# A change to a kernel

A Trainium2 kernel in raw Bass. Each change is traced through the code before it is run; then its result is given, and at the end why.

## The inputs

From the reference program:

~~~python
D_MODEL = 2048
BATCH = 1
SEQ = 256
DEPTH = 1
MIX_WIDTH = D_MODEL
ATTN_WIDTH = MIX_WIDTH // 2
SSM_WIDTH = MIX_WIDTH - ATTN_WIDTH
ATTN_HEAD_DIM = 128
ATTN_HEADS = ATTN_WIDTH // ATTN_HEAD_DIM
MOBA_BLOCK = 256
MOBA_TOPK = 3
Q_CHUNK = 32
SSM_HEAD_DIM = 64
SSM_HEADS = SSM_WIDTH // SSM_HEAD_DIM
SSM_GROUPS = 2
SSM_HEADS_PER_GROUP = SSM_HEADS // SSM_GROUPS
SSM_STATE = 128
SSM_CONV = 4
SSD_CHUNK = 128
XBC_WIDTH = SSM_WIDTH + 2 * SSM_GROUPS * SSM_STATE
IN_COLS = 3 * ATTN_WIDTH + SSM_WIDTH + XBC_WIDTH + SSM_HEADS
SPLIT_POINTS = (ATTN_WIDTH, 2 * ATTN_WIDTH, 3 * ATTN_WIDTH,
                3 * ATTN_WIDTH + SSM_WIDTH, 3 * ATTN_WIDTH + SSM_WIDTH + XBC_WIDTH)
D_FF = 5632
FFN_CONV = 3
EPS = 1e-6
N_META = 16
CONV_W = D_MODEL // 2
N_CONV_GROUPS = 16
CONV_K = 3
RWKV_W = D_MODEL // 2
HEAD_N = 64
N_RWKV_HEADS = RWKV_W // HEAD_N
DECAY_LORA = 96
AAA_LORA = 96
GATE_LORA = 256
FFN_K = 3
RMS_EPS = 1e-6
GN_EPS = 64e-5
DECAY_SCALE = math.exp(-0.5)
def setup_inputs(seed=0):
    out = dict(first_inputs(seed))
    for name, value in second_inputs(seed + 1).items():
        if name != "x":
            out[name + "_2"] = value
    return out
def setup_inputs(seed=0):
    import zlib
    import numpy as np
    out = dict(_drawn_inputs(seed))
    spreads = {}
    factors = {'q_norm_w': 8.0,
     'k_norm_w': 8.0,
     'ssm_norm_w': 3.129,
     'norm2_w': 3.046,
     'ffn_conv_b': 3.011,
     'w_decay_up_2': 126.365,
     'a_up_2': 4.12,
     'a0_2': 3.118,
     'k_k_2': 200.0,
     'k_a_2': 8.184,
     'ln_x_w_2': 200.0,
     'ln_x_b_2': 200.0,
     'meta_tokens_2': 3.142,
     'g_pre_mix_2': 4.021,
     'r_k_2': 7.415,
     'g_post_mix_2': 7.663,
     'g_pre_ffn_2': 5.379,
     'g_post_ffn_2': 7.916,
     'w0_2': 8.0}
    for name, (base, spread) in spreads.items():
        noise = np.random.default_rng([zlib.crc32(name.encode()), seed]).standard_normal(out[name].shape)
        drawn = base * np.exp(spread * noise) if base else spread * noise
        out[name] = __import__('jax').numpy.asarray(drawn.astype(out[name].dtype))
    for name, factor in factors.items():
        out[name] = (out[name] * factor).astype(out[name].dtype)
    return out
~~~

## The kernel

This version passes the check below. Parts that the changes do not touch are left out, as marked.

~~~python
import math
from contextlib import ExitStack
import concourse.bass as bass
from concourse import mybir
ALU = mybir.AluOpType
ACT = mybir.ActivationFunctionType
F32 = mybir.dt.float32
F32R = mybir.dt.float32r
AX_X = mybir.AxisListType.X
P = 128
BIG = 1.0e30
class Semaphores:
# ... lines 13 to 21 left out
    def at(self, name, again=0):
        return self.sem, again * len(self.names) + (self.start + self.names.index(name) + 1)
# ... lines 24 to 37 left out
):
# ... lines 39 to 75 left out
    S = Semaphores(nc)
    landed = [S[f"raw_landed_{j}"] for j in range(NSLOT)]
    rw_pe = [Tally(S[f"rw_tensor_{x}"], "scores l2 l2t tbt l4 l4t p2m l8 p3m ta p4m tk lp pn tv tm akv "
                                        "tr tb um step0 step1 step2") for x in range(2)]
# ... lines 80 to 94 left out
        before = int(name[1]) if what in ("sq", "add", "ss") else HI_NORMS.index(name)
# ... lines 96 to 111 left out
        at = sum(r[1] for r in rows)
# ... lines 113 to 228 left out
    for at, names in enumerate((("l2", "l2t", "l4", "l4t"), ("l8", "lp", "pn", "tt"))):
# ... lines 230 to 292 left out
        table, ends, at, want = [], [], 0, 0
# ... lines 294 to 341 left out
    with nc.Block() as block:
# ... lines 343 to 569 left out
        def _(act):
# ... lines 571 to 897 left out
            hi_group(u + 16)
            low_out(Z_B, c_a0, 8)
            def kk_square(q):
                act.wait_ge(S["kk_scaled"], 2 * q + 2)
                act.activation(scratch(q), M["kk_cur"][:], ACT.Square).then_inc(S["kk_sq"], 1)
            def kk_root(q):
                act.wait_ge(S["kk_max"], q + 1)
                act.activation(scratch(q), scratch(q), ACT.Ln).then_inc(S["kk_root"], 1)
                act.wait_ge(S["kk_root"], 2 * q + 1)
                act.activation(scratch(q), scratch(q), ACT.Exp, scale=-0.5) \
                    .then_inc(S["kk_root"], 1)
            uc = u + 20
            uo = stream.unit0["out2"]
            def decay_exp(dst, src, t, sign):
                act.activation(Z[:, dst, t], Z[:, src, t], ACT.Exp, scale=sign * DECAY) \
                    .then_inc(S["decay_exp"], 1)
            first, others = slice(0, 2), slice(2, RW)
            kk_square(0)
            act.wait_ge(S["decay_prev"], 1)
            decay_exp(Z_A, Z_A, first, -1)
            decay_exp(Z_K, Z_R, first, 1)
            decay_exp(Z_R, Z_R, first, -1)
            hi(uc, 0)
            kk_root(0)
            hi(uc + 1, 1)
            act.dma_start(M["w_low"][:], g_up_2.rearrange("(a p) n -> p a n", p=P)) \
                .then_inc(S["low_landed"], 16)
            act.wait_ge(S["decay_prev"], 2)
            decay_exp(Z_A, Z_A, others, -1)
            hi(uc + 2, 2)
            decay_exp(Z_K, Z_R, others, 1)
            hi(uc + 3, 3)
            decay_exp(Z_R, Z_R, others, -1)
            for n in range(4, BEFORE_LOOP):
                hi(uc + n, n % 4)
            now = [0]
            def until(slot):
                while now[0] < slot:
                    yield
            def gn_square(q):
                act.wait_ge(S["gn_centred"], q + 1)
                act.activation(M["t2"][:], heads(Z_A, q), ACT.Square).then_inc(S["gn_sq"], 1)
            def gn_root(q):
                act.wait_ge(S["gn_used"], q + 1)
                act.activation(M["t2"][:], M["t2"][:], ACT.Ln).then_inc(S["gn_root"], 1)
                act.wait_ge(S["gn_root"], 2 * q + 1)
                act.activation(M["t2"][:], M["t2"][:], ACT.Exp, scale=-0.5) \
                    .then_inc(S["gn_root"], 1)
            def kk_roots():
                for q in range(1, 4):
                    yield from until(K_SQUARE[q])
                    kk_square(q)
                    yield from until(K_ROOT[q])
                    kk_root(q)
            def gn_roots():
                for q in range(3):
                    yield from until(G_BEGIN[q] + 2)
                    gn_square(q)
                    yield from until(G_ROOT[q])
                    gn_root(q)
            def conv_hi(tiles):
                y = y_conv(tiles.start, tiles.stop - tiles.start)
                act.activation(MIX_HI[:, tiles], y[:, :, TC3], ACT.Copy) \
                    .then_inc(S["mix_hi"], 1)
            def first_conv_hi():
                yield from until(LAST_UNIT_0 + 1)
                act.wait_ge(S["cv_done"], 2)
                act.wait_ge(S["unit_used"], uo - 3)
                conv_hi(slice(0, 4))
            side = [kk_roots(), gn_roots(), first_conv_hi()]
            def serve():
                for n, s in HI_SLOT.items():
                    if s == now[0]:
                        hi(uc + n, n % 4)
                for steps in side:
                    next(steps, None)
                now[0] += 1
            def stage(x, i, st):
                pe_at, dve_at, done_at = rw_pe[x].at, rw_dve[x].at, S[f"rw_scalar_{x}"]
                if st == 1:
# ... lines 978 to 983 stand in the diff
                    act.wait_ge(*dve_at("p2", i))
                    act.activation(M["l4"][0:RB], four(4, 0), ACT.Copy).then_inc(done_at, 1)
                elif st == 3:
                    act.wait_ge(*dve_at("p3", i))
                    act.activation(M["l8"][0:RB], four(4, 0), ACT.Copy).then_inc(done_at, 1)
                    act.activation(M["rhs"][0:RB, :, 0:64],
                                   psum[0:RB, 4, 256:512].rearrange("p (h k) -> p h k", k=64),
                                   ACT.Copy).then_inc(done_at, 1)
# ... lines 992 to 997 stand in the diff
                    act.wait_ge(*dve_at("t", i))
                    act.activation(M["rhs"][0:RB, :, 64:P],
                                   psum[0:RB, 4, P:P + 256].rearrange("p (h k) -> p h k", k=64),
                                   ACT.Copy).then_inc(done_at, 1)
# ... lines 1002 to 1008 stand in the diff
            assert now[0] == N_SLOT
            for n, s in HI_SLOT.items():
                if s >= N_SLOT:
                    hi(uc + n, n % 4)
            act.wait_ge(S["cv_done"], 4)
            conv_hi(slice(4, 8))
            hi(uo + 4, 0)
            hi(uo + 5, 1)
            gn_square(3)
            hi(uo + 6, 2)
            hi(uo + 7, 3)
            act.wait_ge(S["gn_done"], 3)
            act.activation(MIX_HI[:, 8:14], Z[:, Z_A, 0:6, PAD + T0 - LEAD:RT], ACT.Copy) \
                .then_inc(S["mix_hi"], 1)
            hi(uo + 8, 0)
            hi(uo + 9, 1)
            gn_root(3)
            hi(uo + 10, 2)
            hi(uo + 11, 3)
            hi_group(uo + 12)
            act.wait_ge(S["gn_done"], 4)
            act.activation(MIX_HI[:, 14:16], Z[:, Z_A, 6:8, PAD + T0 - LEAD:RT], ACT.Copy) \
                .then_inc(S["mix_hi"], 1)
            go = stream.group0["out2"]
            hi_group(uo + 16)
            for d in range(8):
                if d < 7:
                    hi(uo + 20 + 2 * d, 2 * d % 4)
                    hi(uo + 21 + 2 * d, (2 * d + 1) % 4)
                if d == 1:
                    act.activation(head_par[:, 3:4], ones[:, 0:1], ACT.Sqrt) \
                        .then_inc(S["root_table"], 1)
                mixed, sq, n = M["mixed"], M["squares2"], T3
                if d % 2 == 0 and d < 6:
                    continue
                if d == 7:
                    act.wait_ge(S["last_column"], 2)
                    act.activation(sq[:, 6, 0:n], mixed[:, 14, TC3], ACT.Square) \
                        .then_inc(S["mix_sq"], 1)
                    hi(uo + 34, 2)
                    act.wait_ge(S["evicted"], go + 16)
                    act.activation(sq[:, 7, 0:n], mixed[:, 15, TC3], ACT.Square) \
                        .then_inc(S["mix_sq"], 1)
                    continue
                act.wait_ge(S["evicted"], go + 9 + d)
                if d < 6:
                    t = slice(2 * d - 2, 2 * d + 2)
                    half = sq[:, 0:4, 0:n] if d == 1 else sq[:, 4:8, 0:n]
                    if d == 5:
                        act.wait_ge(S["mix_add"], 1)
                else:
                    t = slice(2 * d, 2 * d + 2)
                    half = sq[:, 2 * d - 8:2 * d - 6, 0:n]
                    act.wait_ge(S["mix_add"], 2)
                act.activation(half, mixed[:, t, TC3], ACT.Square).then_inc(S["mix_sq"], 1)
                act.wait_ge(S["mix_sq"], (d + 1) // 2 if d < 6 else d - 2)
                for k in range(t.start, t.stop):
                    act.activation(mixed[:, k, TC3], mixed[:, k, TC3], ACT.Identity,
                                   scale=col(c_postmix + k)).then_inc(S["mix_scaled"], 1)
            act.wait_ge(*norm_at("n3", "ss", 1))
            act.wait_ge(S["root_table"], 2)
            act.activation(rstd[:, 0:T3], psum[:, 7, 0:T3], ACT.Sqrt, scale=1.0 / D,
                           bias=head_par[:, 5:6]).then_inc(S["post_norm"], 1)
            act.wait_ge(S["mix_sq"], 6)
            for k in (14, 15):
                act.activation(M["mixed"][:, k, TC3], M["mixed"][:, k, TC3], ACT.Identity,
                               scale=col(c_postmix + k)).then_inc(S["mix_scaled"], 1)
            hi(uo + 35, 3)
            u = stream.unit0["ffn2"]
            def tiles_hi(g):
                for k in range(4 * g, 4 * g + 4):
                    act.wait_ge(S["post"], 4 + g if g else k + 1)
                    act.activation(MIX_HI[:, k], resid[:, k, TC3], ACT.Identity,
                                   scale=col(c_preffn + k)).then_inc(S["norm_hi"], 1)
            def pre_square(j):
                if j >= 2:
                    act.wait_ge(S["pre_add"], j - 1)
                half = M["squares2"][:, 0:4] if j == 0 else M["squares2"][:, 4:8]
                if j == 0:
                    act.wait_ge(*norm_at("n3", "ss", 1))
# ... lines 1089 to 1108 left out
        def _(dve):
# ... lines 1110 to 1877 left out
                    yield from until(GE[f"c{q}"] + 1)
                    dve.wait_ge(S["evicted"], gc + LOOP_IN2.index(f"c{q}") + 1)
                    dve.tensor_tensor(gate_c[:, :, TCS], gate_c[:, :, TCS], over(rstd[:, TCS], 1, 2),
                                      ALU.mult).then_inc(S["cv_step"], 1)
                    yield from until(GE[f"h{q}"] + 1)
                    dve.wait_ge(S["evicted"], gc + LOOP_IN2.index(f"h{q}") + 1)
                    yield from conv_taps(q)
            def y_of(q):
                return heads(Z_A, q)[:, :, PAD:RT]
            def gn_centre(q):
                b = 2 if q < 3 else 4
                dve.wait_ge(S["gn_mean"], q + 1)
                dve.scalar_tensor_tensor(out=y_of(q), in0=psum[:, b:b + 2, 0:T2], scalar=-1.0 / 64,
                                         in1=y_of(q), op0=ALU.mult, op1=ALU.add) \
                    .then_inc(S["gn_centred"], 1)
            def gn_variance(q):
                b = 2 if q < 3 else 4
                dve.wait_ge(S["gn_ss"], q + 1)
                dve.tensor_scalar(M["t2"][:], psum[:, b:b + 2, 0:RT], 1.0 / 64, GN_EPS, ALU.mult,
                                  ALU.add).then_inc(S["gn_used"], 1)
            def gn_scale(q):
                dve.wait_ge(S["gn_root"], 2 * q + 2)
                link(dve.tensor_tensor(heads(Z_A, q), heads(Z_A, q), M["t2"][:], ALU.mult))
                yield
                for j in (2 * q, 2 * q + 1):
                    y = Z[:, Z_A, j]
                    link(dve.tensor_scalar(y, y, col(c_lnw + j), col(c_lnb + j), ALU.mult, ALU.add))
                yield
                dve.wait_ge(S["bonus_made"], q + 1)
                link(dve.tensor_tensor(y_of(q), y_of(q), bonus[:, 2 * q:2 * q + 2, PAD:RT], ALU.add))
            def gn_gate(q):
                b = 2 if q < 2 else 6
                dve.wait_ge(S["gate_made"], q + 1)
                dve.tensor_tensor(y_of(q), y_of(q), psum[:, b:b + 2, 0:T2], ALU.mult) \
                    .then_inc(S["gn_done"], 1)
            def group_norms():
                for q in range(3):
                    yield from until(G_BEGIN[q] + 1)
                    gn_centre(q)
                    yield from until(G_BEGIN[q] + 3)
                    gn_variance(q)
                    yield from until(G_ROOT[q] + 1)
                    yield from gn_scale(q)
                    yield
                    if q < 2:
                        gn_gate(q)
            def conv_lo(n, tiles):
                dve.wait_ge(S["mix_hi"], 4 + n)
                y = y_conv(tiles.start, tiles.stop - tiles.start)
                dve.tensor_tensor(MIX_LO[:, tiles], y[:, :, TC3],
                                  MIX_HI[:, tiles].bitcast(F32), ALU.subtract) \
                    .then_inc(S["mix_lo"], 1)
            def first_conv_lo():
                yield from until(LAST_UNIT_0 + 2)
                conv_lo(0, slice(0, 4))
            side = [scan_inputs(), convs(), group_norms(), first_conv_lo()]
            def serve():
                for n, s in LO_SLOT.items():
                    if s == now[0]:
                        lo(uc + n, n % 4)
                if now[0] in GROUP_END and now[0] >= PRE:
                    leave_loop(GROUP_END.index(now[0]))
                for steps in side:
                    for _ in range(3 if now[0] < PRE else 2):
                        next(steps, None)
                if now[0] in GROUP_END and now[0] < PRE:
                    leave_loop(GROUP_END.index(now[0]))
                now[0] += 1
            def stage(x, i, st):
                q, tt = 2 * (i // 3) + x, i % 3
                pe_at, own_at, done_at = rw_pe[x].at, rw_dve[x].at, S[f"rw_vector_{x}"]
                state = M[STATE[x]]
                steps = psum[:, STEP_BANK:STEP_BANK + 3]
                if st == 0:
                    if tt == 0:
                        if i:
                            dve.wait_ge(S[f"rw_end_{x}"], i)
                        dve.memset(state[:], 0.0).then_inc(S[f"rw_s_{x}"], 1)
                    dve.wait_ge(*pe_at("scores", i))
                    masked(x, "ldt", 5, AT_LT, "m_ldt", 0)
# ... lines 1958 to 1963 stand in the diff
                    dve.tensor_tensor(M["p"][0:RB], M["ldt"][0:RB], over(M["ident32"][0:RB], 1, 4),
                                      ALU.add).then_inc(done_at, 1)
                elif st == 1:
                    dve.wait_ge(*pe_at("l2t", i))
                    dve.tensor_copy(M["l2"][0:RB], four(4, 0)).then_inc(done_at, 1)
                elif st == 2:
                    dve.wait_ge(*pe_at("p2m", i))
                    dve.tensor_copy(M["l4t"][0:RB], four(4, P)).then_inc(done_at, 1)
                    dve.tensor_tensor(M["p"][0:RB], four(4, 2 * P), M["p"][0:RB], ALU.add) \
                        .then_inc(done_at, 1)
                elif st == 3:
                    dve.wait_ge(*pe_at("ta", i))
                    dve.wait_ge(*own_at("p2", i))
                    dve.tensor_tensor(M["p"][0:RB], four(4, P), M["p"][0:RB], ALU.add) \
                        .then_inc(done_at, 1)
                elif st == 4:
                    dve.wait_ge(*pe_at("tk", i))
                    dve.wait_ge(*own_at("p3", i))
                    dve.tensor_tensor(M["p"][0:RB], four(4, 0), M["p"][0:RB], ALU.add) \
                        .then_inc(done_at, 1)
                    dve.tensor_copy(M["kv_tok"][0:RB, 0], psum[0:RB, 4, P:P + 256]) \
                        .then_inc(done_at, 1)
                elif st == 5:
                    dve.wait_ge(*pe_at("tv", i))
                    dve.tensor_copy(M["lp"][0:RB], four(4, 0)).then_inc(done_at, 1)
                elif st == 6:
                    dve.wait_ge(*pe_at("akv", i))
                    dve.wait_ge(*rw_act[x].at("pn", i))
                    dve.tensor_tensor(M["tt"][0:RB], four(4, 0), M["pn"][0:RB], ALU.add) \
                        .then_inc(done_at, 1)
                elif st == 7:
                    dve.wait_ge(*pe_at("tb", i))
                    dve.tensor_copy(M["trb"][0:RB], psum[0:RB, 5, 0:AT_TB + 256]) \
                        .then_inc(done_at, 1)
                elif st == 8:
                    dve.wait_ge(*pe_at("um", i))
                    dve.tensor_tensor(
                        ru[:].rearrange("k p (c t) -> k p c t", t=RC),
                        steps[:, :, AT_RU:AT_RU + 64].rearrange("k c (p t) -> k p c t", p=2),
                        heads(Z_R, q)[:, :, RB * tt:RB * tt + RB].rearrange(
                            "k p (c t) -> k p c t", t=RC), ALU.add).then_inc(done_at, 1)
                    dve.tensor_tensor(
                        mt[:], steps[:, :, AT_MT:AT_MT + 128].rearrange("k c (p j) -> k c p j", p=2),
                        over(over(M["ident64"][:], 1, 2), 1, 3), ALU.add).then_inc(done_at, 1)
                else:
                    c = st - 9
                    dve.wait_ge(*pe_at(f"step{c}", i))
                    w = M["wc"][:, 2 * q:2 * q + 2, 3 * tt + c:3 * tt + c + 1]
                    dve.tensor_tensor(
                        state[:],
                        steps[:, c, AT_ST:AT_ST + 128].rearrange("k (p j) -> k p j", p=2),
                        w.to_broadcast([P, 2, 64]), ALU.mult).then_inc(S[f"rw_s_{x}"], 1)
                    if c == 2:
                        dve.tensor_copy(
                            heads(Z_A, q)[:, :, RB * tt:RB * tt + RB].rearrange(
                                "k p (c t) -> k p c t", t=RC),
                            steps[:, :, AT_Y:AT_Y + 64].rearrange("k c (p t) -> k p c t", p=2)) \
                            .then_inc(S[f"rw_end_{x}"], 1)
# ... lines 2022 to 2028 stand in the diff
            assert now[0] == N_SLOT
            for steps in side:
                at_once(steps)
            for n, s in LO_SLOT.items():
                if s >= N_SLOT:
                    lo(uc + n, n % 4)
            mixed = M["mixed"]
            u, g0 = stream.unit0["out2"], stream.group0["out2"]
            conv_lo(1, slice(4, 8))
            gn_centre(3)
            gn_gate(2)
            def out_half(n, next_units):
                i, b = divmod(n, 2)
                leave(u + 4 * i + 3 + b, (g0 + n) % 2, mixed[:, 2 * n:2 * n + 2, TC3], T3,
                      how="copied")
                for k in range(2):
                    lo(next_units + k, 2 * b + k)
            def mixed_lo(n, tiles):
                dve.wait_ge(S["mix_hi"], 4 + n)
                dve.tensor_tensor(MIX_LO[:, 8 + tiles.start:8 + tiles.stop],
                                  Z[:, Z_A, tiles, PAD + T0 - LEAD:RT],
                                  MIX_HI[:, 8 + tiles.start:8 + tiles.stop].bitcast(F32),
                                  ALU.subtract).then_inc(S["mix_lo"], 1)
            out_half(0, u + 4)
            out_half(1, u + 6)
            gn_variance(3)
            mixed_lo(2, slice(0, 6))
            out_half(2, u + 8)
            out_half(3, u + 10)
            at_once(gn_scale(3))
            gn_gate(3)
            out_half(4, u + 12)
            out_half(5, u + 14)
            mixed_lo(3, slice(6, 8))
            out_half(6, u + 16)
            out_half(7, u + 18)
            with dve.Fori(0, 3) as i:
                for b in range(2):
                    leave(u + 4 * i + (18 + 2 * b), (g0 + b) % 2,
                          mixed[:, bass.ds(4 * i + 2 * b, 2), TC3], T3, how="added")
                    for k in range(2):
                        lo(u + 4 * i + (20 + 2 * b + k), 2 * b + k)
            leave(u + 30, g0 % 2, mixed[:, 12:14, TC3], T3, how="added")
            lo(stream.unit0["ffn2"], 0)
            lo(stream.unit0["ffn2"] + 1, 1)
            dve.wait_ge(S["root_table"], 1)
            dve.memset(head_par[:, 5:6], EPS).then_inc(S["root_table"], 1)
            last = 2 * ((g0 + 1) % 2)
            dve.wait_ge(S["last_column"], 1)
            dve.tensor_tensor(mixed[:, 14, TC3], psum[:, last, 0:T3], mixed[:, 14, TC3], ALU.add) \
                .then_inc(S["last_column"], 1)
            dve.wait_ge(S["unit_used"], u + 32)
            dve.tensor_tensor(mixed[:, 15, TC3], psum[:, last + 1, 0:T3], mixed[:, 15, TC3],
                              ALU.add).then_inc(S["evicted"], 1)
            u = stream.unit0["ffn2"]
            lo(u + 2, 2)
            dve.wait_ge(S["post_norm"], 1)
            dve.reciprocal(rstd[:, 0:T3], rstd[:, 0:T3]).then_inc(S["post_norm"], 1)
            dve.wait_ge(S["post_norm"], 2)
            sq = M["squares2"]
            def scaled(g):
                dve.wait_ge(S["mix_scaled"], 4 * g + 4)
                m = mixed[:, 4 * g:4 * g + 4, TC3]
                link(dve.tensor_tensor(m, m, over(rstd[:, 0:T3], 1, 4), ALU.mult))
            def tile_post(k):
                dve.wait_ge(S["mix_scaled"], k + 1)
                m = mixed[:, k, TC3]
                link(dve.tensor_tensor(m, m, rstd[:, 0:T3], ALU.mult))
                dve.tensor_tensor(resid[:, k, TC3], resid[:, k, TC3], m, ALU.add) \
                    .then_inc(S["post"], 1)
            def added(g):
                t = slice(4 * g, 4 * g + 4)
                dve.tensor_tensor(resid[:, t, TC3], resid[:, t, TC3], mixed[:, t, TC3], ALU.add) \
                    .then_inc(S["post"], 1)
            def tiles_lo(g):
                norm_lo("n4", c_preffn, TC3, range(4 * g, 4 * g + 4))
            def pre_add(j):
                dve.wait_ge(S["pre_sq"], j + 1)
                if j > 1:
                    dve.wait_ge(S["pre_add"], j - 1)
# ... lines 2109 to 2138 left out
        def _(pe):
# ... lines 2140 to 2666 left out
            def early(x, i, st, j):
# ... lines 2668 to 2670 left out
                if st == 0:
# ... lines 2672 to 2694 left out
                elif st == 1:
                    pe.wait_ge(*dve_at("rkt", i))
                    if together:
                        pe.wait_ge(*rw_dve[1 - x].at("t", j))
                        pe.wait_ge(*rw_act[1 - x].at("rhs_v", j))
                    each_tile(done, M["ldt"], tile_of("ld"), 4, 0)
                    each_tile(done, M["ld"], tile_of("ldt"), 4, P)
                    turned(done, q, tt, Z_B, 7, 0)
                elif st == 2:
                    pe.wait_ge(*act_at("l2t_out", i))
                    pe.wait_ge(*dve_at("l2_out", i))
                    each_tile(done, M["l2t"], tile_of("l2"), 4, 0)
                    each_tile(done, M["l2"], tile_of("l2t"), 4, P)
                    each_tile(done, M["l2"], tile_of("p"), 4, 2 * P)
                elif st == 3:
                    pe.wait_ge(*act_at("l4_out", i))
                    pe.wait_ge(*dve_at("p2", i))
                    each_tile(done, M["l4t"], tile_of("l4"), 4, 0)
                    each_tile(done, M["l4"], tile_of("p"), 4, P)
                    turned(done, q, tt, Z_A, 4, 256)
                elif st == 4:
                    pe.wait_ge(*act_at("rhs_a", i))
                    pe.wait_ge(*dve_at("p3", i))
                    each_tile(done, M["l8"], tile_of("p"), 4, 0)
                    turned(done, q, tt, Z_K, 4, P)
                else:
                    pe.wait_ge(*dve_at("kv_k", i))
                    if tt == 0:
                        pe.wait_ge(S["v_made"], 2 * q + 2)
                    each_tile(done, M["lo"], tile_of("p"), 4, 0)
                    each_tile(done, M["p"], lambda s, h: M["ident32"][s], 4, P)
                    turned(done, q, tt, Z_V, 4, 256)
            def late(x, i, st, j):
                q, tt = 2 * (i // 3) + x, i % 3
                dve_at, act_at, done = rw_dve[x].at, rw_act[x].at, S[f"rw_tensor_{x}"]
                together = 0 <= j < 6
                if st == 6:
                    pe.wait_ge(*dve_at("lp", i))
                    pe.wait_ge(*act_at("kv_v", i))
                    each_tile(done, M["lp"], tile_of("pn"), 4, 0)
                    each_tile(done, M["akt"], lambda s, h: kv[s, 1, 64 * h:64 * h + 64], 4, P, 64)
                elif st == 7:
                    pe.wait_ge(*dve_at("t", i))
                    if together:
                        pe.wait_ge(*rw_dve[1 - x].at("rkt", j))
                    each_tile(done, M["tt"], tile_of(RBT[x]), 5, 0)
                    each_tile(done, M["tt"], lambda s, h: b_tok[s, 64 * h:64 * h + 64], 5, AT_TB, 64)
                elif st == 8:
                    pe.wait_ge(*dve_at("trb", i))
                    pe.wait_ge(*act_at("rhs_v", i))
                    if together:
                        pe.wait_ge(*rw_act[1 - x].at("b_tok", j))
                    by_head(rhs_part(0), t_rbt, AT_RU, RC, True, True)
                    by_head(rhs_part(0), t_b, AT_MT, 64, False, True).then_inc(done, 1)
                else:
                    c, state = st - 9, M[STATE[x]]
                    if c == 0:
                        pe.wait_ge(*dve_at("mt", i))
                        by_head(t_b, rhs_part(1), AT_ST, 64)
                        by_head(tok(kv, 0), tok(kv, 1), AT_ST, 64)
                    pe.wait_ge(S[f"rw_s_{x}"], 10 * (i // 3) + 1 + 3 * tt + c)
                    if c == 2:
                        by_head(rhs_part(1), t_rbt, AT_Y, RC, chunks=(1,))
                        by_head(tok(kv, 1), tile_of(RKT[x]), AT_Y, RC, chunks=(1,))
                    for p in range(2):
                        for e in range(2):
                            at = AT_Y + RC * p
                            pe.matmul(psum[halfp[e], STEP_BANK + c, at:at + RC], state[halfp[e], p],
                                      ru[halfp[e], p, RC * c:RC * c + RC], start=False, stop=True,
                                      skip_group_check=True)
                    for p in range(2):
                        for e in range(2):
                            at = AT_ST + 64 * p
                            mm = pe.matmul(psum[halfp[e], STEP_BANK + c, at:at + 64],
                                           mt[halfp[e], c, p], state[halfp[e], p], start=False,
                                           stop=True, skip_group_check=True)
                    mm.then_inc(done, 1)
                    if c == 1:
                        by_head(rhs_part(1), t_rbt, AT_Y, RC, chunks=(0, 2))
                        by_head(tok(kv, 1), tile_of(RKT[x]), AT_Y, RC, chunks=(0, 2))
            for _ in range(PRE):
                fill()
            for g in range(STAGES):
# ... lines 2778 to 2787 stand in the diff
            pe.wait_ge(S["evicted"], g0)
            pe.wait_ge(S["gn_used"], 3)
            pe.wait_ge(S["mix_lo"], 4)
            for i in range(4):
                for j in range(2):
                    for b in range(2):
                        if j == 0:
                            bank_free(g0 + 2 * i + b)
                        unit(u + 4 * i + 2 * j + b, 2 * j + b, (g0 + b) % 2, MIX_HI, MIX_LO,
                             4 * j, T3, j == 0, j == 1)
                    if i == 0 and j == 0:
                        gn_gate(2)
                        gn_mean(3)
                        pe.wait_ge(S["mix_lo"], 5)
                if i == 0:
                    gn_gate(3)
                    gn_squares(3)
            pe.wait_ge(S["mix_lo"], 7)
            with pe.Fori(0, 3) as i:
                out_units(u + 4 * i + 16, g0 + 2 * i + 8, (MIX_HI, MIX_LO), T3, 1, g0 % 2)
            half_group(u + 28, g0 + 14, 0, (MIX_HI, MIX_LO), T3, 1, g0 % 2)
            bank_free(g0 + 15)
            for c in range(2):
                for j in range(2):
                    pe.wait_ge(S["lo_done"], u + 31 + j)
                    for r in range(RK):
                        out_ = psum[:, 2 * ((g0 + 1) % 2) + c, 0:T3]
                        at = 256 * r + P * c
                        wh, wl = w_hi[:, 2 + j, at:at + P], w_lo[:, 2 + j, at:at + P]
                        k = 8 + 4 * j + r
                        xh, xl = MIX_HI[:, k], MIX_LO[:, k]
                        pe.matmul(out_, wh, xh, start=j == 0 and r == 0, stop=False)
                        pe.matmul(out_, wh, xl, start=False, stop=False)
                        mm = pe.matmul(out_, wl, xh, start=False, stop=j == 1 and r == RK - 1)
                    if c == 1:
                        mm.then_inc(S["unit_used"], 1)
                if c == 0:
                    mm.then_inc(S["last_column"], 1)
            pe.wait_ge(S["mix_add"], 4)
            pe.matmul(psum[:, 7, 0:T3], ones[:], ss_part[:, 0:T3], start=True, stop=False)
            for k in range(4, 8):
                pe.wait_ge(S["mix_sq"], max(4, k - 1))
                mm = pe.matmul(psum[:, 7, 0:T3], ones[:], M["squares2"][:, k, 0:T3], start=False,
                               stop=k == 7)
            mm.then_inc(S["norm_ss"], 1)
            for _ in range(WARM):
                pe.matmul(psum[:, 6, 0:P], ones[:], ident[:], start=True, stop=True)
            ffn("ffn2", "n4", T3, (MIX_HI, MIX_LO), True)
_INS = [
    "x", "norm1_w", "w_in", "q_norm_w", "k_norm_w", "ssm_conv_w", "ssm_conv_b", "dt_bias", "a_log",
    "d_skip", "ssm_norm_w", "w_out", "norm2_w", "w_up", "ffn_conv_w", "ffn_conv_b", "w_down",
    "meta_tokens_2", "g_pre_mix_2", "w_in_2", "conv_w_2", "mu_rwkv_2", "w_decay_up_2", "w0_2",
    "a_up_2", "a0_2", "g_up_2", "k_k_2", "k_a_2", "r_k_2", "ln_x_w_2", "ln_x_b_2", "w_out_2",
    "g_post_mix_2", "g_pre_ffn_2", "w_gate_up_2", "conv_ffn_2", "w_down_2", "g_post_ffn_2",
]
def kernel(**inputs):
    import numpy as np
    from concourse import bacc
    from concourse.bass_utils import run_bass_kernel_spmd
    nc = bacc.Bacc("TRN2", target_bir_lowering=False, num_devices=1)
    arrays, args = {}, []
    for name in _INS:
        a = np.ascontiguousarray(inputs[name])
        arrays[f"in_{name}"] = a
        args.append(nc.dram_tensor(f"in_{name}", a.shape, mybir.dt.from_np(a.dtype),
                                   kind="ExternalInput").ap())
    x = arrays["in_x"]
    out = nc.dram_tensor("out_x", x.shape, mybir.dt.from_np(x.dtype), kind="ExternalOutput").ap()
    two_blocks(nc, *args, out)
    got = run_bass_kernel_spmd(nc, [arrays], core_ids=[0])
    return got.results[0]["out_x"]
~~~

## The check

Each version is built for the chip and then run in the instruction-level simulator with its race detector on. The run must end, and the outputs must be finite and agree with the reference within bounds. A version can fail by a data race, a semaphore race, a deadlock, NaN or inf, wrong values, a read of memory that it has not written, or a refusal by the build. The simulator fills memory that was never written with NaN and refuses most reads of bytes that still belong to an earlier tile.

## Change 1, to the kernel above

~~~diff
--- before.py
+++ after.py
@@ -978,6 +978,9 @@
                     act.wait_ge(*dve_at("l2_out", i))
                     act.activation(M["l2t"][0:RB], four(4, P), ACT.Copy).then_inc(done_at, 1)
                     act.wait_ge(*pe_at("tbt", i))
+                    j = i if x else i - 1
+                    if j >= 0:
+                        act.wait_ge(*rw_pe[1 - x].at("tb", j))
                     act.activation(M["b_tok"][0:RB], psum[0:RB, 7, 0:256], ACT.Copy) \
                         .then_inc(done_at, 1)
                 elif st == 2:
@@ -992,6 +995,9 @@
                 elif st == 5:
                     act.wait_ge(*dve_at("lp", i))
                     act.activation(M["pn"][0:RB], four(4, P), ACT.Copy).then_inc(done_at, 1)
+                    j = i if x else i - 1
+                    if j >= 0:
+                        act.wait_ge(*rw_pe[1 - x].at("step2", j))
                     act.activation(M["kv_tok"][0:RB, 1], psum[0:RB, 4, 256:512], ACT.Copy) \
                         .then_inc(done_at, 1)
                 elif st == 6:
@@ -1002,7 +1008,7 @@
             for _ in range(PRE):
                 serve()
             for g in range(STAGES):
-                for x in ((1, 0) if g % 12 < 6 else (0, 1)):
+                for x in ((0, 1) if g % 12 < 6 else (1, 0)):
                     if 0 <= g - 6 * x < 72:
                         stage(x, *divmod(g - 6 * x, 12))
                 serve()
@@ -1958,6 +1964,9 @@
                     masked(x, "ld", 5, AT_L, "m_ld")
                     masked(x, "lo", 5, AT_L, "m_lo")
                     masked(x, RBT[x], 5, AT_LT, "m_r", 1)
+                    j = i if x else i - 1
+                    if j >= 0:
+                        dve.wait_ge(*rw_pe[1 - x].at("akv", j))
                     masked(x, "akt", 5, AT_KA, "m_a", 0)
                     masked(x, RKT[x], 5, AT_KA, "m_r", 1)
                     dve.wait_ge(*own_at("ldt", i))
@@ -2022,7 +2031,7 @@
             for _ in range(PRE):
                 serve()
             for g in range(STAGES):
-                for x in ((1, 0) if g % 12 < 6 else (0, 1)):
+                for x in ((0, 1) if g % 12 < 6 else (1, 0)):
                     if 0 <= g - 6 * x < 72:
                         stage(x, *divmod(g - 6 * x, 12))
                 serve()
@@ -2778,10 +2787,10 @@
                 x = g // 6 % 2
                 i, st = divmod(g - 6 * x, 12)
                 j, st_late = divmod(g - 6 * (1 - x), 12)
+                if 0 <= i < 6:
+                    early(x, i, st, j)
                 if 0 <= j < 6:
                     late(1 - x, j, st_late, i)
-                if 0 <= i < 6:
-                    early(x, i, st, j)
                 fill()
             assert now[0] == N_SLOT
             u, g0 = stream.unit0["out2"], stream.group0["out2"]
~~~

### Trace

1. The diff, hunk by hunk.
 - ACT `st == 1`: a new wait on `rw_pe[1 - x].at("tb", j)` before the copy of bank 7 into `M["b_tok"]`.
 - ACT `st == 5`: a new wait on `rw_pe[1 - x].at("step2", j)` before the copy of bank 4, columns 256:512, into `M["kv_tok"][0:RB, 1]`.
 - ACT loop: the order of the two streams inside one slot is swapped.
 - DVE `st == 0`: a new wait on `rw_pe[1 - x].at("akv", j)` before `masked(x, "akt", ...)`.
 - DVE loop: the same swap.
 - PE loop: `early` now precedes `late` in each slot.

2. The swap by number. For g = 0..5, `g % 12 < 6`, stream 0 is in stages 0..5 and stream 1 in none. At g = 6, stream 1 is at (0,0) and stream 0 at (0,6). At g = 12, stream 0 is at (1,0) and stream 1 at (0,6). The new tuple is (0,1) for `g % 12 < 6` and (1,0) otherwise, so the early stream comes first on ACT and DVE. PE uses `x = g // 6 % 2` as the early stream, so all three engines agree.

3. Indices of the new waits. For x = 1, g = 12i + 6 + st, so stream 0 is at (i, st + 6) and j = i. For x = 0, g = 12i + st, so stream 1 is at (i - 1, st + 6) and j = i - 1, skipped at i = 0. At the last trip, x = 1, i = 5 gives j = 5, which exists. The names `tb`, `step2` and `akv` all stand in the `rw_pe` list, and `at` adds `again * len(self.names)`, so the wait names that exact trip.

4. Can the `akv` wait deadlock? At g = 12, DVE runs stream 0 stage 0 and stops before `akt`. PE runs `early(0,1,0)`, then `late(1,0,6)`, which waits on `lp` and `kv_v` of stream 1. Those come from DVE and ACT stage 5 at g = 11. Nothing there needs `akt` of g = 12, so `akv` arrives and DVE goes on. DVE stage 6 of stream 1 follows and yields `t`. PE at g = 13 then finds `rkt`, `t` and `rhs_v`. This closes, provided the hidden lines of `early` stage 0 wait on nothing from stage 6 of the other stream. Early stage 1 carries the printed `t` and `rhs_v` waits.

5. Can the ACT waits deadlock? At g = 13, ACT stage 1 of stream 0 needs `l2_out`, `tbt`, then `tb` of stream 1. PE issues early 1 and then late 7, which needs `t` (g = 12) and `rkt` (g = 12). Neither depends on `b_tok` of g = 13. The `b_tok` wait stands in late 8, a slot later. At g = 17, ACT stage 5 needs `step2`; PE late 11 needs the `rw_s` count made by DVE stage 10 at g = 16. No `fill()` stands between early and late, and `serve` still follows both stages. No cycle appears.

6. `akt`: is the old tile still being read? Late 6 reads it with `each_tile(done, M["akt"], ..., 4, P, 64)`. Formerly late 6 preceded the scores on PE, so the `scores` wait covered it. Now the scores come first, and the new `akv` wait covers that read instead. `akv` is the last tally before `tr`, and the Trainium skill (TensorE) says matmuls start and complete in program order. Closed.

7. `b_tok`: read by late 7 of the other stream, now after early 1, so `tbt` no longer proves that read over. `tb` does, since `each_tile(..., b_tok, 5, AT_TB, 64)` is the second group of late 7. Later stages use `t_b`, whose definition is left out; DVE copies that product into `trb`, which suggests they read `trb`.

8. `kv_tok`: half 1 is read by late 6, 9, 10 and 11. In late 11 the `kv, 1` reads precede `mm.then_inc(done, 1)`, so `step2` covers them. Half 0 is read in late 9 (`tok(kv, 0)`) and written in DVE stage 4 behind `tk`, which PE issues a slot after late 9. Closed.

9. `rhs`: ACT stage 3 writes columns 0:64 behind `p3`, hence behind `ta`, one slot after late 8 read `rhs_part(0)`. Late 9 shares the slot of stage 3 but names `rhs_part(1)`, the columns 64:128 if parts follow the two ACT writes. ACT stage 6 writes 64:128 behind `t`, hence after `akv`, which follows late 11 of the other stream. No new overlap.

10. Other shared tiles. `p` and `lo` are last read in early 5; the next write is behind `scores` a slot later, still later on PE. `ldt` and `ld` are read in early 1, six slots from the next write. `pn`, `lp`, `tt`, `trb`, `ru` and `mt` are each remade by a stage whose PE wait follows the old reader by at least one slot. `RKT[x]` is last read by the stream's own late 11, before its next scores.

11. Banks. Bank 4: early 5, late 6, early 1 keep their mutual order, and early 1 waits `t` and `rhs_v`. Bank 7: early 1 follows `rkt`, and DVE made `rkt` after stage 11 of its own queue, so the step results are read. Late 8 writes the step banks after `b_tok`; that wait suggests these banks are 5 to 7.

12. Bank 5 at the slot border is the sharp place. At g = 23, PE runs `early(1,1,5)` and `late(0,1,11)`. At g = 24, `early(0,2,0)` writes scores into bank 5, while DVE stage 11 of stream 0 may still read `steps[:, :, AT_Y:AT_Y + 64]`. Formerly late 6 stood between and waited on `lp`, which DVE made after stage 11. That cover is gone: late 6 is now behind the scores, and `lp` is now made before stage 11 on DVE. An explicit `rw_end_{x}` wait in early stage 0 would close it, and that semaphore does rise once per trip. The deciding lines (2672 to 2694) are left out, so no fault is shown here.

13. The final trip has no early 0 behind it. At g = 71, DVE runs stage 5 of stream 1 and then stage 11 of stream 0. At g = 73, late 7 of stream 1 writes bank 5 after waiting `t`, which DVE makes at g = 72, after stage 11. Closed by `pe.wait_ge(*dve_at("t", i))`.

14. Weighing. The three reads exposed by the swap, `akt`, `b_tok` and `kv_tok` half 1, each have a new wait that names the last reader, and no cycle follows. The riskiest access is the score write into bank 5 after the stream's own late 11. Its guard would be in unprinted lines; if absent, a data race would come first. The kernel writes direct release waits elsewhere, even the `t` wait in early 1 that the old order made redundant. The forecast is a pass, with that bank as the reservation.

Verdict before the run: it passes the check (chance of passing: 70 in 100).

### Result

The version passed the check.

## Why change 1 passed

A near version failed with a data race:

~~~text
RaceCondition: Single-core race (core 0)
WRITE(b_tok) without proper synchronization with prior op READ(b_tok) which is PE instruction #10734, but this WRITE is only synchronized with PE instructions through #10721.
Prior Instruction I-12559 :  PE Matmult out=[dt.float32@psum_set+2688:[[4096, 32], [1, 64]]] in=[dt.float32@b_tok_set:[[256, 32], [1, 64]], dt.float32@gap_lo_set+4128:[[5120, 32], [1, 32]]] start_tensor_calc=True stop_tensor_calc=True tile_size=(32, 32) tile_position=(0, 0) 
[cut]
~~~

From that version to this one:

~~~diff
--- before.py
+++ after.py
@@ -979,4 +979,7 @@
                     act.activation(M["l2t"][0:RB], four(4, P), ACT.Copy).then_inc(done_at, 1)
                     act.wait_ge(*pe_at("tbt", i))
+                    j = i if x else i - 1
+                    if j >= 0:
+                        act.wait_ge(*rw_pe[1 - x].at("tb", j))
                     act.activation(M["b_tok"][0:RB], psum[0:RB, 7, 0:256], ACT.Copy) \
                         .then_inc(done_at, 1)
@@ -993,4 +996,7 @@
                     act.wait_ge(*dve_at("lp", i))
                     act.activation(M["pn"][0:RB], four(4, P), ACT.Copy).then_inc(done_at, 1)
+                    j = i if x else i - 1
+                    if j >= 0:
+                        act.wait_ge(*rw_pe[1 - x].at("step2", j))
                     act.activation(M["kv_tok"][0:RB, 1], psum[0:RB, 4, 256:512], ACT.Copy) \
                         .then_inc(done_at, 1)
~~~

Putting `early` before `late` on PE removes an ordering that ACT had relied on. In the kernel before the change, late stage 7 read `b_tok` before early stage 1 of the other stream reached `tbt`, so `act.wait_ge(*pe_at("tbt", i))` also proved that read finished. After the swap, `tbt` is counted first and the `b_tok` matmuls follow it.

The line that keeps `b_tok` right is `act.wait_ge(*rw_pe[1 - x].at("tb", j))`. In `late`, `each_tile(done, M["tt"], lambda s, h: b_tok[s, 64 * h:64 * h + 64], 5, AT_TB, 64)` is the second group of stage 7, and `tb` follows `tr` in the tally.

The near version lacks that wait, and also the `step2` wait before the `kv_tok` copy, on which its message is silent. The message sets a write of `b_tok`, which in the printed code is ACT's, against PE `I-12559`, which reads `b_tok_set`. The write is synchronized only through #10721, while the read is #10734.

The deciding rule is that a completion count proves only the PE work up to that count. The code's tally, the message and the Trainium skill's statement that matmuls complete in program order support it. The wait closes no cycle: late stage 7 needs `t` and `rkt` from the slot before, not the new `b_tok`.

On a chip. No chip run of this version is shown, and a pass in the simulator leaves that open.

The trace in hindsight. The forecast was right. Step 7 decided it: `tbt` no longer proves the old `b_tok` read over, and `tb` does; the near run confirms the first half. Step 10 is false in "six slots from the next write": early 1 at g = 1 reads `ldt` and `ld`, and DVE stage 0 writes them again at g = 6, five slots later. Its conclusion stands. Step 12 rested on left-out lines of early stage 0; the pass settles that the checker finds bank 5 ordered there, but does not show which line orders it. Step 4 left the same lines open for a deadlock, and the run ended. Steps 7, 9 and 11 inferred `t_b`, `rhs_part` and the step banks from partial code.

To carry over. When two groups of PE work swap order, take every buffer the now later group reads and check that its next writer waits, directly or through another engine's count, on that group's own count or on a PE count that still comes after it, not on a count that used to come after it. Then check that the reader needs nothing produced behind the new wait.
